# A change to a kernel

A Trainium2 kernel in raw Bass. Each change is traced through the code before it is run; then its result is given, and at the end why.

## The inputs

From the reference program:

~~~python
D_MODEL = 1024
BATCH = 1
SEQ = 512
DEPTH = 2
DEC_BATCH = 8
DEC_SEQ = 1
PAST_LEN = 4096
PAGE_SIZE = 128
N_AB = (DEPTH + 1) // 2
N_C = DEPTH // 2
EPS = 1e-6
D_A = D_MODEL // 2
CONV_W = 31
H_B = 4
D_BV = D_MODEL // 2
D_BK = D_BV // 2
DK_B = D_BK // H_B
DV_B = D_BV // H_B
GATE_RANK = 16
GATE_TAU = 16.0
GLA_CHUNK = 64
D_IN_AB = 2 * D_A + 2 * D_BK + 2 * D_BV + GATE_RANK
H_C = 16
D_NOPE = 64
D_ROPE = 32
D_V = 64
R_Q = 384
R_KV = 256
D_IN_C = R_Q + R_KV + D_ROPE
ROPE_BASE = 10000.0
MLA_SCALE = (D_NOPE + D_ROPE) ** -0.5
Q_BLOCK = 128
H_P = 8
N_KEYS = 128
N_EXPERTS = N_KEYS * N_KEYS
D_KEY = 256
D_HALF = D_KEY // 2
TOPK = 16
PEER_BLOCK = 128
kernel_name = 'hybrid_conv_gla_mla_peer_step'
~~~

The reference program's inputs, by name, type and shape:

~~~text
x_prompt: float32 [1, 512, 1024]
x_sample: float32 [8, 1, 1024]
cache_ckv: float32 [1, 320, 128, 256]
cache_kpe: float32 [1, 320, 128, 32]
state_conv: float32 [1, 8, 30, 512]
state_gla: float32 [1, 8, 4, 64, 128]
page_table: int32 [8, 32]
ab_norm: float32 [1, 1024]
ab_w_in: float32 [1, 1024, 2576]
conv_w: float32 [1, 31, 512]
conv_b: float32 [1, 512]
conv_ln_g: float32 [1, 512]
conv_ln_b: float32 [1, 512]
gla_w_gate: float32 [1, 16, 256]
gla_b_gate: float32 [1, 256]
gla_head_g: float32 [1, 128]
ab_w_out: float32 [1, 1024, 1024]
c_norm: float32 [1, 1024]
c_w_in: float32 [1, 1024, 672]
c_q_norm: float32 [1, 384]
c_kv_norm: float32 [1, 256]
c_w_q_b: float32 [1, 384, 1536]
c_w_uk: float32 [1, 256, 16, 64]
c_w_uv: float32 [1, 256, 16, 64]
c_w_out: float32 [1, 1024, 1024]
ffn_norm: float32 [2, 1024]
peer_w_q: float32 [2, 1024, 2048]
peer_keys: float32 [2, 8, 2, 128, 128]
peer_u: float32 [2, 16384, 1024]
peer_v: float32 [2, 16384, 1024]
final_norm: float32 [1024]
~~~

## The kernel

This version passes the check below. Parts that the changes do not touch are left out, as marked.

~~~python
from contextlib import ExitStack
import numpy as np
import concourse.bass as bass
from concourse import mybir
F32 = mybir.dt.float32
I32 = mybir.dt.int32
U32 = mybir.dt.uint32
ALU = mybir.AluOpType
ACT = mybir.ActivationFunctionType
AX = mybir.AxisListType
D_MODEL, SEQ, DEC_BATCH, PAST_LEN, PAGE = 1024, 512, 8, 4096, 128
EPS = 1e-6
# ... lines 13 to 15 left out
H_C, D_NOPE, D_ROPE, D_V, R_Q, R_KV = 16, 64, 32, 64, 384, 256
D_IN_C = R_Q + R_KV + D_ROPE
ROPE_BASE = 10000.0
MLA_SCALE = (D_NOPE + D_ROPE) ** -0.5
H_P, N_KEYS, D_KEY, D_HALF, TOPK = 8, 128, 256, 128, 16
N_EXPERTS = N_KEYS * N_KEYS
KC = D_MODEL // 128
TOK = SEQ + DEC_BATCH
NT = SEQ // 128
PAD = CONV_W - 1
NEG_MASK = -1.0e30
LEVELS = 7
NP = PAST_LEN // PAGE
# ... lines 29 to 32 left out
def bc(ap, shape):
    return ap.to_broadcast(shape)
# ... lines 35 to 39 left out
    def sem(name):
        made.append(nc.alloc_semaphore(prefix + name))
        return made[-1]
# ... lines 43 to 58 left out
        def sb(name, shape, dt=F32):
            return ctx.enter_context(nc.sbuf_tensor("a_" + name, shape, dt))
        sem = signals(nc, ctx, "a_")
# ... lines 62 to 87 left out
        ones = sb("ones", [128, 128])
        eps = sb("eps", [128, 1])
        masks = sb("masks", [128, LEVELS + 1, 128], I32)
        own_seq = sb("own_seq", [DEC_BATCH, DEC_BATCH])
# ... lines 92 to 123 left out
        half = TOK // 2
# ... lines 125 to 138 left out
        consts, r_gained = sem("consts"), sem("r_gained")
# ... lines 140 to 152 left out
        o_ps, osq_ready, hms_ready, hroot_ready, b_ready, bT_ps, bT_ready = (
            sem("o_ps"), sem("osq_ready"), sem("hms_ready"), sem("hroot_ready"), sem("b_ready"), sem("bT_ps"), sem("bT_ready"))
# ... lines 155 to 642 left out
        def sb(name, shape, dt=F32):
            return ctx.enter_context(nc.sbuf_tensor(f"p{layer}_{name}", shape, dt))
        def psum(name, shape):
            return ctx.enter_context(nc.psum_tensor(f"p{layer}_{name}", shape, F32))
        sem = signals(nc, ctx, f"p{layer}_")
        rows = sb("rows", [128, RING, 2 * D_MODEL])
        w_q = sb("w_q", [128, KC, H_P * D_KEY])
        keysT = sb("keysT", [128, 2 * H_P * N_KEYS])
# ... lines 651 to 653 left out
        iota16 = sb("iota16", [128, TOPK])
        spread = sb("spread", [DEC_BATCH, 128])
        gatherT = sb("gatherT", [128, DEC_BATCH])
        own_k = sb("own_k", [128, TOPK])
# ... lines 658 to 684 left out
        smp = sb("smp", [DEC_BATCH, 2, H_P * TOPK])
# ... lines 686 to 694 left out
        turn = psum("turn", [128, D_MODEL])
        q_bank = psum("q_bank", [128, 512])
        s_bank = psum("s_bank", [128, 512])
        loaded, w_q_first, w_q_in, zeroed = sem("loaded"), sem("w_q_first"), sem("w_q_in"), sem("zeroed")
        sq_ready, root_ready, xn_ready, xT_ps, xT_ready, xcur_ready = (sem("sq_ready"), sem("root_ready"), sem("xn_ready"), sem("xT_ps"), sem("xT_ready"), sem("xcur_ready"))
        q_ps, q_ready, s_ps, s_ready, routed, rel_ready, ex_ready = (sem("q_ps"), sem("q_ready"), sem("s_ps"), sem("s_ready"), sem("routed"), sem("rel_ready"), sem("ex_ready"))
        qT_ps, qT_ready, looked = sem("qT_ps"), sem("qT_ready"), sem("looked")
        rt, inv_ready, gates_ready, gate_copied = sem("rt"), sem("inv_ready"), sem("gates_ready"), sem("gate_copied")
# ... lines 703 to 775 left out
            def exps(m, n):
                act.wait_ge(rel_ready, m + 1)
                nc.scalar.activation(ex[0:n, :], rel[0:n, :], ACT.Exp, accum_out=ex_sum[0:n, :]).then_inc(ex_ready, 1)
# ... lines 779 to 1061 left out
            def scores(m, h, n, first=False):
                if not first:
                    pe.wait_ge(s_ready, m)
                pe.wait_ge(qT_ready, m + 1)
                for c in range(2):
                    last = nc.tensor.matmul(s_bank[0:n, 128 * c:128 * c + 128], qT[:, c, 0:n], keysT[:, bass.ds((2 * h + c) * N_KEYS, N_KEYS)], start=True, stop=True)
                last.then_inc(s_ps, 1)
# ... lines 1069 to 1155 left out
def latent_projections(nc, w, out, ident, x_sb, smp):
    with ExitStack() as ctx:
        def sb(name, shape, dt=F32):
            return ctx.enter_context(nc.sbuf_tensor("c_" + name, shape, dt))
        sem = signals(nc, ctx, "c_")
# ... lines 1161 to 1163 left out
        w_uv = sb("w_uv", [128, 2, H_C * D_V])
# ... lines 1165 to 1168 left out
        cos2 = sb("cos2", [128, NT + 1, D_ROPE])
        sin2 = sb("sin2", [128, NT + 1, D_ROPE])
        eps = sb("eps", [128, 1])
        causal = sb("causal", [128, 128])
# ... lines 1173 to 1178 left out
        ckv = sb("ckv", [128, 2, R_KV])
        ckvT = sb("ckvT", [128, 2, 128])
# ... lines 1181 to 1192 left out
        sums = sb("sums", [128, H_C])
        oT = rot[:, :, :, :].rearrange("p b h d -> p (b h d)").rearrange("p (k n) -> p k n", k=KC)
        ps = [ctx.enter_context(nc.psum_tensor(f"c_ps{i}", [128, 1024], F32)) for i in range(4)]
        small_in, w_in_in, wqb_in, wuk_in, wout_in = sem("small_in"), sem("w_in_in"), sem("wqb_in"), sem("wuk_in"), sem("wout_in")
        consts, sq_ready, root_ready, dve_step, xs_ready, xT_ps, xT_ready, z_ps = (sem("consts"), sem("sq_ready"), sem("root_ready"), sem("dve_step"), sem("xs_ready"), sem("xT_ps"), sem("xT_ready"), sem("z_ps"))
        zsq_ready, zroot_ready, lat_ready, latT_ps, cqT_ready, ckvT_ready = (sem("zsq_ready"), sem("zroot_ready"), sem("lat_ready"), sem("latT_ps"), sem("cqT_ready"), sem("ckvT_ready"))
        q_ps, q_ready, k_ps, k_used, v_ps, v_ready, rope_ready, qT_ps, qT_act, qT_dve = (sem("q_ps"), sem("q_ready"), sem("k_ps"), sem("k_used"), sem("v_ps"), sem("v_ready"), sem("rope_ready"), sem("qT_ps"), sem("qT_act"), sem("qT_dve"))
        s_ps, max_ready, neg_ready, p_ready, pT_ps, pT_ready, o_ps, o_ready, oT_ps, oT_ready, y_ps, y_used = (sem(n) for n in (
# ... lines 1201 to 1205 left out
        def _(sp):
# ... lines 1207 to 1214 left out
            for t in range(NT + 1):
# ... lines 1216 to 1221 left out
                sp.dma_start(ckv_dst, ckv[0:n, t % 2, :]).then_inc(stores, 16)
                sp.dma_start(kpe_dst, kz[0:n, t % 2, 64:96]).then_inc(stores, 16)
                sp.wait_ge(stores, 32 * (t + 1))
        @block.gpsimd
# ... lines 1226 to 1231 stand in the diff
                n = rows_of(t)
                if t:
                    act.wait_ge(xs_ready, t)
                if t >= 2:
                    act.wait_ge(oT_ps, t - 1)
# ... lines 1237 to 1243 stand in the diff
                act.wait_ge(z_ps, t + 1)
                junk = q[0:n, :, :].rearrange("p h d -> p (h d)")
                nc.scalar.activation(junk[:, 512:512 + R_Q], ps[0][0:n, 0:R_Q], ACT.Square, scale=R_Q ** -0.5, accum_out=rstd2[0:n, 0:1])
                nc.scalar.activation(junk[:, 1024:1024 + R_KV], ps[0][0:n, 512:512 + R_KV], ACT.Square, scale=R_KV ** -0.5, accum_out=rstd2[0:n, 1:2]).then_inc(zsq_ready, 1)
                act.wait_ge(zsq_ready, t + 1)
                nc.scalar.activation(rstd2[0:n, :], rstd2[0:n, :], ACT.Sqrt, bias=eps[0:n, :]).then_inc(zroot_ready, 1)
# ... lines 1250 to 1270 left out
                for h in range(H_C):
# ... lines 1272 to 1277 left out
                    nc.scalar.activation(prob[:, i % 2, 0:keys], ps[0][:, 512 * (i % 2):512 * (i % 2) + keys], ACT.Exp, scale=MLA_SCALE,
                                         bias=nmax[:, 1, i % 2:i % 2 + 1], accum_out=sums[:, h:h + 1]).then_inc(p_ready, 1)
# ... lines 1280 to 1282 left out
        def _(dve):
# ... lines 1284 to 1288 left out
            def rotate(dst, src, n, heads, t, tmp):
                c = bc(cos2[0:n, t, :].unsqueeze(1), [n, heads, D_ROPE])
                nc.vector.tensor_tensor(tmp[0:n, 1, 0:heads, 0:16], src[:, :, 16:32], bc(sin2[0:n, t, 0:16].unsqueeze(1), [n, heads, 16]), ALU.mult)
                nc.vector.tensor_tensor(tmp[0:n, 1, 0:heads, 16:32], src[:, :, 0:16], bc(sin2[0:n, t, 16:32].unsqueeze(1), [n, heads, 16]), ALU.mult)
# ... lines 1293 to 1299 stand in the diff
                step(nc.vector.reciprocal(rstd[0:n, :], rstd[0:n, :]))
                nc.vector.tensor_scalar(xs[0:n, :], x_sb[0:n, t, :], rstd[0:n, :], None, ALU.mult).then_inc(xs_ready, 1)
            def turn_in(t):
                n = rows_of(t)
                dve.wait_ge(xT_ps, t + 1)
                nc.vector.tensor_tensor(xT[:, :, 0:n], ps[3][:, :].rearrange("p (k n) -> p k n", k=KC)[:, :, 0:n], bc(norm_col[:].unsqueeze(2), [128, KC, n]), ALU.mult).then_inc(xT_ready, 1)
            scale_rows(0)
            turn_in(0)
            for t in range(NT + 1):
# ... lines 1309 to 1319 left out
                if t:
                    dve.wait_ge(y_ps, t)
                    nc.vector.tensor_tensor(x_sb[:, t - 1, :], x_sb[:, t - 1, :], ps[2][:, :], ALU.add).then_inc(y_used, 1)
                dve.wait_ge(latT_ps, t + 1)
                nc.vector.tensor_tensor(cqT[:, :, 0:n], ps[3][:, 0:384].rearrange("p (c n) -> p c n", c=3)[:, :, 0:n], bc(qn_col[:].unsqueeze(2), [128, 3, n]), ALU.mult).then_inc(cqT_ready, 1)
                if t < NT:
                    dve.wait_ge(k_ps, t + 1)
                    nc.vector.tensor_copy(kT[0:64, 0:8, cols_of(t)], ps[3][0:64, :].rearrange("p (h n) -> p h n", h=8)).then_inc(k_used, 1)
                    nc.vector.tensor_copy(kT[0:64, 8:16, cols_of(t)], ps[2][0:64, :].rearrange("p (h n) -> p h n", h=8)).then_inc(k_used, 1)
# ... lines 1329 to 1335 stand in the diff
                    nc.vector.tensor_copy(smp["qp"][:], bc(q[0:n, :, 64:96].unsqueeze(2), [n, H_C, 4, D_ROPE]))
# ... lines 1337 to 1341 left out
                def turn_out(i):
                    dve.wait_ge(pT_ps, i + 1)
                    if i >= 2:
                        dve.wait_ge(o_ps, i - 1)
                    nc.vector.tensor_copy(probT[:, i % 2, 0:keys], ps[1][:, 512 * (i % 2):512 * (i % 2) + keys]).then_inc(pT_ready, 1)
# ... lines 1347 to 1367 left out
        def _(pe):
# ... lines 1369 to 1374 left out
            def project(t, part):
                n = rows_of(t)
                at, lo, hi = ((0, 0, R_Q), (512, R_Q, D_IN_C))[part]
# ... lines 1378 to 1387 left out
            for t in range(NT + 1):
# ... lines 1389 to 1426 left out
                def scores(h):
                    i = H_C * t + h
                    if h >= 2:
                        pe.wait_ge(p_ready, i - 1)
                    dst = ps[0][:, 512 * (i % 2):512 * (i % 2) + keys]
                    nc.tensor.matmul(dst, qT[:, h, :], kT[:, h, 0:keys], start=True, stop=False)
                    nc.tensor.matmul(dst[:, 128 * t:128 * t + 128], ident[:], causal[:], start=False, stop=True).then_inc(s_ps, 1)
                def turn(h):
# ... lines 1435 to 1441 left out
                def weighted(h):
                    i = H_C * t + h
                    pe.wait_ge(pT_ready, i + 1)
                    for b in range(t + 1):
                        last = nc.tensor.matmul(ps[2][:, 64 * h:64 * h + 64], probT[:, i % 2, 128 * b:128 * b + 128], v[:, b, 64 * h:64 * h + 64], start=(b == 0), stop=(b == t))
                    last.then_inc(o_ps, 1)
# ... lines 1448 to 1464 left out
                pe.wait_ge(wout_in, 16)
# ... lines 1466 to 1469 left out
def latent_sample(nc, w, ident, x_sb, smp):
    B, NQ = DEC_BATCH, 4
    BUFS = 3
# ... lines 1473 to 1491 stand in the diff
            return past[:, b % BUFS, slot // KEYS_8, at:at + n]
# ... lines 1493 to 1547 stand in the diff
                    pool.wait_ge(o_ps, b - BUFS + 1)
                for g in range(PIECES):
                    nc.gpsimd.indirect_dma_start(out=past[:, b % BUFS, g, :], out_offset=None, in_=w["cache_rows"],
                                                 in_offset=bass.IndirectOffsetOnAxis(ap=row_ids[:, PIECES * b + g:PIECES * b + g + 1], axis=0)
                                                 ).then_inc(past_in[b % BUFS][g], 16)
        @block.scalar
        def _(act):
            nc.scalar.copy(kp_self[:], smp["kpeT"][64:96, :]).then_inc(kps_ready, 1)
# ... lines 1556 to 1580 stand in the diff
        def _(dve):
            dve.wait_ge(table_in, 48)
# ... lines 1583 to 1651 stand in the diff
        def _(pe):
            pe.wait_ge(table_ready, 1)
            nc.tensor.matmul(m_bank[:, 256:256 + NB], spread[:], table_f[:], start=True, stop=True).then_inc(ids_ps, 1)
# ... lines 1655 to 1658 left out
            last.then_inc(qnT_ps, 1)
            for h in range(H_C):
# ... lines 1661 to 1772 stand in the diff
            last.then_inc(y_ps, 1)
# ... lines 1774 to 1780 stand in the diff
        gain = ctx.enter_context(nc.sbuf_tensor("f_gain", [128, D_MODEL], F32))
        eps = ctx.enter_context(nc.sbuf_tensor("f_eps", [128, 1], F32))
        sq = ctx.enter_context(nc.sbuf_tensor("f_sq", [128, D_MODEL], F32))
        rstd = ctx.enter_context(nc.sbuf_tensor("f_rstd", [128, NT + 1], F32))
        sem = signals(nc, ctx, "f_")
        gain_in, eps_set, sq_ready, root_ready, inv_ready, y_ready, y_out = (sem(n) for n in (
# ... lines 1787 to 1792 left out
        def _(sp):
            sp.dma_start(gain[:], w["final_norm"].unsqueeze(0).to_broadcast([128, D_MODEL])).then_inc(gain_in, 16)
            for t in range(NT + 1):
                sp.wait_ge(y_ready, t + 1)
                dst = out["y_prompt"][0, 128 * t:128 * t + 128, :] if t < NT else out["y_sample"][:, 0, :]
# ... lines 1798 to 1819 left out
def constants():
    p = np.arange(128)
    masks = np.zeros((128, LEVELS + 1, 128), np.int32)
# ... lines 1823 to 1829 left out
    inv = np.power(np.float32(ROPE_BASE), -np.arange(D_ROPE // 2, dtype=np.float32) / np.float32(D_ROPE // 2)).astype(np.float32)
    ang = (pos[:, :, None] * inv).astype(np.float32)
    cos, sin = np.cos(ang).astype(np.float32), np.sin(ang).astype(np.float32)
# ... lines 1833 to 1839 stand in the diff
            "gatherT": (p[:, None] // TOPK == np.arange(DEC_BATCH)[None, :]).astype(np.float32),
# ... lines 1841 to 1860 left out
def program(nc, w, out):
    with ExitStack() as ctx:
        ident = ctx.enter_context(nc.sbuf_tensor("ident", [128, 128], F32))
        x_sb = ctx.enter_context(nc.sbuf_tensor("x_sb", [128, NT + 1, D_MODEL], F32))
        x_in = ctx.enter_context(nc.semaphore("x_in"))
        with nc.Block() as block:
            @block.sync
            def _(sp):
                sp.dma_start(ident[:], w["ident"]).then_inc(x_in, 16)
                for t in range(NT):
                    sp.dma_start(x_sb[:, t, :], w["x_prompt"][0, 128 * t:128 * t + 128, :]).then_inc(x_in, 16)
                sp.dma_start(x_sb[0:DEC_BATCH, NT, :], w["x_sample"][:, 0, :]).then_inc(x_in, 16)
# ... lines 1873 to 1875 left out
        with ExitStack() as odd:
            smp = sample_buffers(nc, odd)
            latent_projections(nc, w, out, ident, x_sb, smp)
# ... lines 1879 to 1885 stand in the diff
         "new_conv_prompt": (1, 1, PAD, D_A), "new_conv_sample": (1, DEC_BATCH, PAD, D_A),
# ... lines 1887 to 1892 left out
    arrays.update((k, a) for k, a in constants().items() if k in _USED)
    arrays.update((k, f()) for k, f in laid_out({n: np.asarray(a) for n, a in inputs.items()}).items() if k in _USED)
# ... lines 1895 to 1900 left out
~~~

## The check

Each version is built for the chip and then run in the instruction-level simulator with its race detector on. The run must end, and the outputs must be finite and agree with the reference within bounds. A version can fail by a data race, a semaphore race, a deadlock, NaN or inf, wrong values, a read of memory that it has not written, or a refusal by the build. The simulator fills memory that was never written with NaN and refuses most reads of bytes that still belong to an earlier tile.

## Change 1, to the kernel above

~~~diff
--- before.py
+++ after.py
@@ -1226,6 +1226,7 @@
         def _(pool):
             nc.gpsimd.memset(eps[:], EPS).then_inc(consts, 1)
             nc.gpsimd.memset(kz[:], 0.0).then_inc(consts, 1)
+            nc.gpsimd.memset(smp["ckv"][:], 0.0).then_inc(consts, 1)
         @block.scalar
         def _(act):
             def mean_square(t):
@@ -1237,7 +1238,7 @@
                 nc.scalar.activation(o[0:n, :], x_sb[0:n, t, :], ACT.Square, scale=D_MODEL ** -0.5, accum_out=rstd[0:n, :]).then_inc(sq_ready, 1)
                 act.wait_ge(sq_ready, t + 1)
                 nc.scalar.activation(rstd[0:n, :], rstd[0:n, :], ACT.Sqrt, bias=eps[0:n, :]).then_inc(root_ready, 1)
-            act.wait_ge(consts, 2)
+            act.wait_ge(consts, 3)
             mean_square(0)
             for t in range(NT + 1):
                 n = rows_of(t)
@@ -1293,7 +1294,7 @@
                 step(nc.vector.tensor_tensor(tmp[0:n, 0, 0:heads, :], src, c, ALU.mult))
                 return nc.vector.tensor_tensor(dst, tmp[0:n, 0, 0:heads, :], tmp[0:n, 1, 0:heads, :], ALU.add)
             dve.wait_ge(small_in, 16 * N_SMALL)
-            dve.wait_ge(consts, 2)
+            dve.wait_ge(consts, 3)
             def scale_rows(t):
                 n = rows_of(t)
                 dve.wait_ge(root_ready, t + 1)
@@ -1329,7 +1330,7 @@
                 dve.wait_ge(q_ready, 2 * (t + 1))
                 if t == NT:
                     dve.wait_ge(lat_ready, NT + 1)
-                    nc.vector.tensor_copy(smp["ckv"][:], ckv[0:n, t % 2, :])
+                    nc.vector.tensor_copy(smp["ckv"][0:n], ckv[0:n, t % 2, :])
                     rotate(q[0:n, :, 64:96], q[0:n, :, 64:96], n, H_C, t, rot).then_inc(rope_ready, 1)
                     dve.wait_ge(rope_ready, t + 1)
                     nc.vector.tensor_copy(smp["qn"][:], q[0:n, :, 0:64])
@@ -1473,19 +1474,27 @@
     KEYS_8 = 8
     PIECES = NP // KEYS_8
     NB = B * PIECES
+    G = NP // NQ
+    M = 2 * H_C
+    KEYS = NQ * 128
+    TURNS = G + 2
+    CKV_BUFS = 6
     with ExitStack() as ctx:
         def sb(name, shape, dt=F32):
             return ctx.enter_context(nc.sbuf_tensor("d_" + name, shape, dt))
         sem = signals(nc, ctx, "d_")
-        w_ukT = sb("w_ukT", [128, H_C // 2, R_KV])
-        w_uv = sb("w_uv", [128, 2, H_C * D_V])
+        w_up = sb("w_up", [128, 2 * H_C * D_V])
+        w_ukT = w_up[:, :].rearrange("p (h r) -> p h r", h=H_C // 2)
+        w_uv = w_up[:, :].rearrange("p (c n) -> p c n", c=2)
         table = sb("table", [KEYS_8, NB], I32)
         table_f = sb("table_f", [KEYS_8, NB])
         spread = sb("spread", [KEYS_8, 128])
         part = sb("part", [128, 1])
         row_ids = sb("row_ids", [128, NB], I32)
         four = sb("four", [128, NQ])
-        ones = sb("ones", [128, 128])
+        fold = sb("fold", [128, 128])
+        fold_h = sb("fold_h", [128, H_C])
+        one = sb("one", [1, 1])
         past = sb("past", [128, BUFS, PIECES, KEYS_8 * (R_KV + D_ROPE)])
         def latent(b, slot, c=None):
             at, n = (R_KV * (slot % KEYS_8), R_KV) if c is None else (R_KV * (slot % KEYS_8) + 128 * c, 128)
@@ -1493,55 +1502,77 @@
         W_OUT_IN = (B - 3) % BUFS
         w_out = past[:, W_OUT_IN].rearrange("p s r -> p (s r)")[:, 0:KC * D_MODEL].rearrange("p (k n) -> p k n", k=KC)
         qnT = sb("qnT", [128, H_C // 2, B])
-        qlT = sb("qlT", [128, 2, B, H_C])
-        qpT = sb("qpT", [128, B, NQ, H_C])
-        qp_self = sb("qp_self", [32, B, H_C])
+        qlT = sb("qlT", [128, 2, B, M])
+        qpT = sb("qpT", [128, B, NQ, M])
+        qp_self = sb("qp_self", [32, B, M])
         kp_self = sb("kp_self", [32, B])
-        self_s = sb("self_s", [1, B * H_C])
-        self_row = sb("self_row", [1, B, R_KV])
-        ckvT = sb("ckvT", [128, 2, NQ * 2 * 128])
-        kpeT = sb("kpeT", [128, NP // NQ, 128])
-        sc = sb("sc", [128, 2, NP + 1, H_C])
-        m1 = sb("m1", [128, H_C])
-        mx = sb("mx", [H_C, 1])
-        dmx = sb("dmx", [H_C, H_C])
-        sums = sb("sums", [128, H_C])
-        inv = sb("inv", [H_C, 1])
-        o_n = sb("o_n", [H_C, R_KV])
+        self_s = sb("self_s", [128, B, B])
+        ckvT = sb("ckvT", [128, CKV_BUFS, 2, KEYS])
+        kpeT = sb("kpeT", [128, G, 128])
+        sc = sb("sc", [128, 2 * KEYS])
+        self_e = sb("self_e", [128, 128])
+        pT = sb("pT", [128, G, 128])
+        self_pT = sb("self_pT", [128, M])
+        m1 = sb("m1", [128, 2])
+        mx = sb("mx", [1, M])
+        nmx = sb("nmx", [1, 4, M])
+        nbias = sb("nbias", [128, 1])
+        sums = sb("sums", [128, 2])
+        total = sb("total", [128, 1])
+        inv = sb("inv", [128, 1])
+        o_n = sb("o_n", [128, R_KV])
         olT = sb("olT", [128, 2, H_C, B])
         oT = sb("oT", [128, KC, B])
         turn = [ctx.enter_context(nc.psum_tensor(f"d_turn{i}", [128, 1024], F32)) for i in range(2)]
-        s_bank = ctx.enter_context(nc.psum_tensor("d_s", [128, 512], F32))
+        s_bank = ctx.enter_context(nc.psum_tensor("d_s", [128, 2 * KEYS], F32))
         m_bank = ctx.enter_context(nc.psum_tensor("d_m", [128, 512], F32))
-        o_bank = [ctx.enter_context(nc.psum_tensor(f"d_o{i}", [128, 512], F32)) for i in range(2)]
-        loaded, wout_in, table_in, consts = sem("loaded"), sem("wout_in"), sem("table_in"), sem("consts")
+        o_bank = ctx.enter_context(nc.psum_tensor("d_o", [128, 2 * R_KV], F32))
+        m1_row, bias_col, total_cols = m_bank[0:1, 0:128], m_bank[:, 128:129], m_bank[:, 132:134]
+        fold_out, self_turned = m_bank[:, 192:192 + 2 * H_C], m_bank[:, 256:384]
+        def group(j):
+            return slice(M * j, M * j + M)
+        def buf(g):
+            return ckvT[:, g % CKV_BUFS]
+        loaded, uv_in, wout_in, table_in, consts = sem("loaded"), sem("uv_in"), sem("wout_in"), sem("table_in"), sem("consts")
         table_ready, ids_ps, ids_ready = sem("table_ready"), sem("ids_ps"), sem("ids_ready")
         past_in = [[sem(f"past_in{b}_{g}") for g in range(PIECES)] for b in range(BUFS)]
-        qnT_ps, qnT_ready, ql_ps, ql_ready, qp_ps, qp_ready, self_ps, self_ready, row_in, kps_ready = (sem(n) for n in (
-            "qnT_ps", "qnT_ready", "ql_ps", "ql_ready", "qp_ps", "qp_ready", "self_ps", "self_ready", "row_in", "kps_ready"))
-        kpeT_ps, kpeT_ready, turn_ps, turn_act, turn_dve, turn_used, sc_ready = (sem(n) for n in (
-            "kpeT_ps", "kpeT_ready", "turn_ps", "turn_act", "turn_dve", "turn_used", "sc_ready"))
-        self_put, m1_ready, m1T_ps, mx_ready, dmx_ready, mb_ps, rel_ready, p_ready, sum_ready, sumb_ps, inv_ready, o_ps, o_used, masked, olT_ps, olT_ready = (sem(n) for n in (
-            "self_put", "m1_ready", "m1T_ps", "mx_ready", "dmx_ready", "mb_ps", "rel_ready", "p_ready", "sum_ready", "sumb_ps", "inv_ready", "o_ps", "o_used", "masked", "olT_ps", "olT_ready"))
+        qnT_ps, qnT_ready, ql_ps, ql_ready, qp_ps, qp_ready, self_ps, self_ready, kps_ready = (sem(n) for n in (
+            "qnT_ps", "qnT_ready", "ql_ps", "ql_ready", "qp_ps", "qp_ready", "self_ps", "self_ready", "kps_ready"))
+        turn_ps, turn_act, turn_dve, s_ps = sem("turn_ps"), sem("turn_act"), sem("turn_dve"), sem("s_ps")
+        max_ready, m1_ready, m1T_ps, mx_ready, nmx_ready, bias_ps, bias_ready, e_ready, self_e_ready = (sem(n) for n in (
+            "max_ready", "m1_ready", "m1T_ps", "mx_ready", "nmx_ready", "bias_ps", "bias_ready", "e_ready", "self_e_ready"))
+        self_turn_ps, self_pT_ready, total_ps, total_ready, inv_ready, o_ps, o_used, fold_ps, olT_ready = (sem(n) for n in (
+            "self_turn_ps", "self_pT_ready", "total_ps", "total_ready", "inv_ready", "o_ps", "o_used", "fold_ps", "olT_ready"))
         oT_ps, oT_ready, y_ps, y_used = sem("oT_ps"), sem("oT_ready"), sem("y_ps"), sem("y_used")
         block = ctx.enter_context(nc.Block())
-        G = NP // NQ
-        RELATIVE_AT = 3
+        KPE, PT = 0, 7
+        GROUP_TURN = (1, 2, 3, 4, 5, 6, 8, 9)
+        def turn_count(i, b):
+            return TURNS * b + i + (b == 0 and i < PT)
+        def turned(i, b):
+            return (turn_act, TURNS // 2 * b + i // 2 + (b == 0 and i < PT)) if i % 2 else (turn_dve, TURNS // 2 * b + i // 2 + 1)
+        def weights_use(b):
+            return (PT, b + 1) if b + 1 < B else (0, B)
+        def weights_turned(b):
+            return turned(PT, b + 1) if b + 1 < B else (turn_act, TURNS // 2 * B)
         @block.sync
         def _(sp):
             sp.dma_start(table[:], w["page_cols"]).then_inc(table_in, 16)
             sp.dma_start(spread[:], w["spread"]).then_inc(table_in, 16)
             sp.dma_start(part[:], w["sixteenth"]).then_inc(table_in, 16)
-            sp.dma_start(w_ukT[:], w["w_ukT"]).then_inc(loaded, 16)
+            sp.dma_start(w_ukT, w["w_ukT"]).then_inc(loaded, 16)
             sp.dma_start(four[:], w["four"]).then_inc(loaded, 16)
-            sp.dma_start(self_row[:].rearrange("a b r -> a (b r)"), smp["ckv"][:]).then_inc(row_in, 16)
-            sp.dma_start(w_uv[:], w["c_w_uv"][0].rearrange("(k p) h n -> p k (h n)", p=128)).then_inc(wout_in, 16)
+            sp.dma_start(fold[:], w["fold"]).then_inc(loaded, 16)
+            sp.dma_start(fold_h[:], w["fold_h"]).then_inc(loaded, 16)
+            sp.wait_ge(ql_ps, 1)
+            sp.dma_start(w_uv, w["c_w_uv"][0].rearrange("(k p) h n -> p k (h n)", p=128)).then_inc(uv_in, 16)
             sp.wait_ge(o_ps, B - 2)
             sp.dma_start(w_out, w["c_w_out"][0].rearrange("(k p) n -> p k n", p=128)).then_inc(wout_in, 16)
         @block.gpsimd
         def _(pool):
-            nc.gpsimd.memset(ones[:], 1.0).then_inc(consts, 1)
-            nc.gpsimd.memset(sc[:, :, NP, :], NEG_MASK).then_inc(consts, 1)
+            nc.gpsimd.memset(one[:], 1.0).then_inc(consts, 1)
+            nc.gpsimd.memset(self_s[:], NEG_MASK).then_inc(consts, 1)
+            nc.gpsimd.memset(self_e[:], 0.0).then_inc(consts, 1)
             pool.wait_ge(ids_ready, 1)
             for b in range(B):
                 if b >= BUFS:
@@ -1556,25 +1587,40 @@
             act.wait_ge(qnT_ps, 1)
             nc.scalar.copy(qnT[:].rearrange("p h b -> p (h b)"), m_bank[:, 0:64]).then_inc(qnT_ready, 1)
             act.wait_ge(ql_ps, 1)
-            for odd in range(2):
-                nc.scalar.copy(qlT[:].rearrange("p c b (a o) -> p o c a b", o=2)[:, odd], turn[0][:, 512 * odd:512 * odd + 128].rearrange("p (c a b) -> p c a b", c=2, a=8)).then_inc(ql_ready, 1)
-            act.wait_ge(self_ps, 1)
-            nc.scalar.copy(self_s[:], m_bank[0:1, 0:B * H_C]).then_inc(self_ready, 1)
+            for twin in range(2):
+                for odd in range(2):
+                    nc.scalar.copy(qlT[:, :, :, H_C * twin:H_C * twin + H_C].rearrange("p c b (a o) -> p o c a b", o=2)[:, odd],
+                                   turn[0][:, 512 * odd:512 * odd + 128].rearrange("p (c a b) -> p c a b", c=2, a=8)).then_inc(ql_ready, 1)
+            act.wait_ge(consts, 3)
+            def page_out(b, g):
+                act.wait_ge(turn_ps, turn_count(GROUP_TURN[g], b))
+                nc.scalar.copy(buf(g).rearrange("p c n -> p (c n)"), turn[1][:, :]).then_inc(turn_act, 1)
             def exps(b):
-                act.wait_ge(rel_ready, b + 1)
-                nc.scalar.activation(sc[:, b % 2], sc[:, b % 2], ACT.Exp, scale=MLA_SCALE).then_inc(p_ready, 1)
+                act.wait_ge(bias_ps, b + 1)
+                nc.scalar.copy(nbias[:], bias_col).then_inc(bias_ready, 1)
+                act.wait_ge(bias_ready, b + 1)
+                if b:
+                    act.wait_ge(total_ps, b)
+                    act.wait_ge(self_turn_ps, b)
+                    act.wait_ge(turn_ps, turn_count(*weights_use(b - 1)))
+                nc.scalar.activation(sc[:], s_bank[:, :], ACT.Exp, bias=nbias[:], scale=MLA_SCALE, accum_out=sums[:, 0:1]).then_inc(e_ready, 1)
+                nc.scalar.activation(self_e[:, 0:B], self_s[:, b, :], ACT.Exp, bias=nbias[:], scale=MLA_SCALE, accum_out=sums[:, 1:2]).then_inc(self_e_ready, 1)
+            def weights_out(b):
+                act.wait_ge(turn_ps, turn_count(*weights_use(b)))
+                nc.scalar.copy(pT[:].rearrange("p g n -> p (g n)"), turn[1][:, :]).then_inc(turn_act, 1)
+                act.wait_ge(self_turn_ps, b + 1)
+                nc.scalar.copy(self_pT[:], self_turned[:, 0:M]).then_inc(self_pT_ready, 1)
             for b in range(B):
-                act.wait_ge(kpeT_ps, b + 1)
-                nc.scalar.copy(kpeT[:].rearrange("p g n -> p (g n)"), turn[0][:, :]).then_inc(kpeT_ready, 1)
-                for g in range(1, G, 2):
-                    i = b * G + g
-                    act.wait_ge(turn_ps, i + 1)
-                    if i >= 2:
-                        act.wait_ge(turn_used, i - 1)
-                    nc.scalar.copy(ckvT[:, i % 2, :], turn[1 - i % 2][:, :]).then_inc(turn_act, 1)
-                    if b and g == RELATIVE_AT:
-                        exps(b - 1)
+                page_out(b, 0)
+                page_out(b, 2)
+                if b:
+                    exps(b - 1)
+                page_out(b, 4)
+                if b:
+                    weights_out(b - 1)
+                page_out(b, 7)
             exps(B - 1)
+            weights_out(B - 1)
             act.wait_ge(oT_ps, 1)
             nc.scalar.copy(oT[:].rearrange("p k b -> p (k b)"), m_bank[:, 0:64]).then_inc(oT_ready, 1)
         @block.vector
@@ -1583,69 +1629,67 @@
             nc.vector.tensor_copy(table_f[:], table[:]).then_inc(table_ready, 1)
             dve.wait_ge(ids_ps, 1)
             nc.vector.tensor_scalar(row_ids[:], m_bank[:, 256:256 + NB], 128.0 / KEYS_8, part[:], ALU.mult, ALU.add).then_inc(ids_ready, 1)
-            dve.wait_ge(loaded, 32)
+            dve.wait_ge(loaded, 64)
             dve.wait_ge(qp_ps, 1)
             src = turn[1][:, 0:128].rearrange("p (h b) -> p b h", b=B)
-            nc.vector.tensor_copy(qp_self[:], src[0:32]).then_inc(qp_ready, 1)
-            nc.vector.tensor_tensor(qpT[:], bc(src.unsqueeze(2), [128, B, NQ, H_C]), bc(four[:].unsqueeze(1).unsqueeze(3), [128, B, NQ, H_C]), ALU.mult).then_inc(qp_ready, 1)
+            for twin in range(2):
+                at = slice(H_C * twin, H_C * twin + H_C)
+                nc.vector.tensor_copy(qp_self[:, :, at], src[0:32]).then_inc(qp_ready, 1)
+                nc.vector.tensor_tensor(qpT[:, :, :, at], bc(src.unsqueeze(2), [128, B, NQ, H_C]), bc(four[:].unsqueeze(1).unsqueeze(3), [128, B, NQ, H_C]), ALU.mult).then_inc(qp_ready, 1)
+            dve.wait_ge(consts, 3)
+            dve.wait_ge(self_ps, 1)
+            nc.vector.tensor_copy(self_s[0:M].rearrange("p a b -> p (a b)")[:, 0:B * B:B + 1], m_bank[0:M, 0:B]).then_inc(self_ready, 1)
             dve.wait_ge(self_ready, 1)
-            dve.wait_ge(consts, 2)
+            def rope_out(b):
+                dve.wait_ge(turn_ps, turn_count(KPE, b))
+                nc.vector.tensor_copy(kpeT[:].rearrange("p g n -> p (g n)"), turn[0][:, :]).then_inc(turn_dve, 1)
+            def page_out(b, g):
+                dve.wait_ge(turn_ps, turn_count(GROUP_TURN[g], b))
+                nc.vector.tensor_copy(buf(g).rearrange("p c n -> p (c n)"), turn[0][:, :]).then_inc(turn_dve, 1)
+            def partial_max(b):
+                dve.wait_ge(s_ps, 2 * (b + 1))
+                nc.vector.tensor_reduce(m1[:, 0:1], s_bank[:, :], AX.X, ALU.max).then_inc(max_ready, 1)
+                dve.wait_ge(max_ready, b + 1)
+                if b:
+                    dve.wait_ge(m1T_ps, b)
+                nc.vector.tensor_tensor(m1[:, 1:2], m1[:, 0:1], self_s[:, b, b:b + 1], ALU.max).then_inc(m1_ready, 1)
             def largest(b):
                 dve.wait_ge(m1T_ps, b + 1)
-                nc.vector.tensor_reduce(mx[:], m_bank[0:H_C, 0:128], AX.X, ALU.max).then_inc(mx_ready, 1)
+                nc.vector.tensor_reduce(mx[:], m1_row.rearrange("p (j h) -> p h j", j=4), AX.X, ALU.max).then_inc(mx_ready, 1)
                 dve.wait_ge(mx_ready, b + 1)
-                nc.vector.tensor_scalar(dmx[:], ident[0:H_C, 0:H_C], mx[:], None, ALU.mult).then_inc(dmx_ready, 1)
-            def relative(b):
-                dve.wait_ge(mb_ps, b + 1)
-                nc.vector.tensor_tensor(sc[:, b % 2], sc[:, b % 2], bc(m_bank[:, 256:256 + H_C].unsqueeze(1), [128, NP + 1, H_C]), ALU.subtract).then_inc(rel_ready, 1)
-            def partial_sums(b):
-                dve.wait_ge(p_ready, b + 1)
-                nc.vector.tensor_reduce(sums[:], sc[:, b % 2].rearrange("p g h -> p h g"), AX.X, ALU.add).then_inc(sum_ready, 1)
+                if b:
+                    dve.wait_ge(bias_ps, b)
+                nc.vector.tensor_scalar(nmx[:], bc(mx[:].unsqueeze(1), [1, 4, M]), -MLA_SCALE, None, ALU.mult).then_inc(nmx_ready, 1)
             def normed(b):
-                dve.wait_ge(sumb_ps, b + 1)
-                nc.vector.reciprocal(inv[:], m_bank[0:H_C, 288:289]).then_inc(inv_ready, 1)
+                dve.wait_ge(total_ps, b + 1)
+                nc.vector.tensor_reduce(total[:], total_cols, AX.X, ALU.add).then_inc(total_ready, 1)
+                dve.wait_ge(total_ready, b + 1)
+                nc.vector.reciprocal(inv[:], total[:]).then_inc(inv_ready, 1)
                 dve.wait_ge(inv_ready, b + 1)
                 dve.wait_ge(o_ps, b + 1)
-                nc.vector.tensor_scalar(o_n[:], o_bank[b % 2][0:H_C, 0:R_KV], inv[:], None, ALU.mult).then_inc(o_used, 1)
-            def turned_out(b):
-                dve.wait_ge(olT_ps, b + 1)
-                nc.vector.tensor_copy(olT[:, :, :, b], o_bank[b % 2][:, R_KV:R_KV + 2 * H_C].rearrange("p (c h) -> p c h", c=2)).then_inc(olT_ready, 1)
+                if b:
+                    dve.wait_ge(fold_ps, b)
+                nc.vector.tensor_scalar(o_n[:], o_bank[:, 0:R_KV], inv[:], None, ALU.mult).then_inc(o_used, 1)
+            def folded(b):
+                dve.wait_ge(fold_ps, b + 1)
+                nc.vector.tensor_copy(olT[:, :, :, b], fold_out.rearrange("p (c h) -> p c h", c=2)).then_inc(olT_ready, 1)
             for b in range(B):
-                for g in range(0, G, 2):
-                    i = b * G + g
-                    dve.wait_ge(turn_ps, i + 1)
-                    if i >= 2:
-                        dve.wait_ge(turn_used, i - 1)
-                    nc.vector.tensor_copy(ckvT[:, i % 2, :], turn[1 - i % 2][:, :]).then_inc(turn_dve, 1)
-                    if b and g == 0:
-                        largest(b - 1)
-                    if b and g == 2:
-                        relative(b - 1)
-                    if b >= 2 and g == 4:
-                        normed(b - 2)
-                    if b and g == 4:
-                        partial_sums(b - 1)
-                    if b >= 2 and g == 6:
-                        turned_out(b - 2)
-                dve.wait_ge(turn_used, G * (b + 1))
-                own = sc[:, b % 2]
+                rope_out(b)
+                page_out(b, 1)
                 if b >= 2:
-                    dve.wait_ge(o_ps, b - 1)
-                nc.vector.tensor_copy(own[:, 0:NP, :].rearrange("p g h -> p (g h)"), s_bank[:, :]).then_inc(sc_ready, 1)
-                if b >= 2:
-                    nc.vector.memset(own[:, NP, :], NEG_MASK).then_inc(masked, 1)
-                    dve.wait_ge(masked, b - 1)
-                nc.vector.tensor_copy(own[0:1, NP, :], self_s[:, H_C * b:H_C * b + H_C]).then_inc(self_put, 1)
-                dve.wait_ge(self_put, b + 1)
-                dve.wait_ge(sc_ready, b + 1)
-                nc.vector.tensor_reduce(m1[:], own.rearrange("p g h -> p h g"), AX.X, ALU.max).then_inc(m1_ready, 1)
+                    folded(b - 2)
+                if b:
+                    largest(b - 1)
+                page_out(b, 3)
+                page_out(b, 5)
+                page_out(b, 6)
+                if b:
+                    normed(b - 1)
+                partial_max(b)
+            folded(B - 2)
             largest(B - 1)
-            relative(B - 1)
-            normed(B - 2)
-            partial_sums(B - 1)
-            turned_out(B - 2)
             normed(B - 1)
-            turned_out(B - 1)
+            folded(B - 1)
             dve.wait_ge(y_ps, 1)
             nc.vector.tensor_tensor(x_sb[0:B, NT, :], x_sb[0:B, NT, :], turn[0][0:B, :], ALU.add).then_inc(y_used, 1)
         @block.tensor
@@ -1661,112 +1705,140 @@
                 last = nc.tensor.transpose(turn[1][:, 8 * h:8 * h + 8], smp["qp"][:, h].rearrange("p a d -> p (a d)"), ident[0:B, 0:B])
             last.then_inc(qp_ps, 1)
             pe.wait_ge(qnT_ready, 1)
-            pe.wait_ge(loaded, 32)
+            pe.wait_ge(loaded, 64)
             for h in range(H_C):
                 rows = slice(64 * (h % 2), 64 * (h % 2) + 64)
                 for c in range(2):
                     at = 512 * (h % 2) + 64 * c + 8 * (h // 2)
                     last = nc.tensor.matmul(turn[0][:, at:at + 8], w_ukT[rows, h // 2, 128 * c:128 * c + 128], qnT[rows, h // 2, :], start=True, stop=True)
             last.then_inc(ql_ps, 1)
-            pe.wait_ge(ql_ready, 2)
-            pe.wait_ge(qp_ready, 2)
+            pe.wait_ge(ql_ready, 4)
+            pe.wait_ge(qp_ready, 4)
             pe.wait_ge(kps_ready, 1)
             for b in range(B):
-                dst = m_bank[0:1, H_C * b:H_C * b + H_C]
+                dst = m_bank[0:M, b:b + 1]
                 for c in range(2):
-                    nc.tensor.matmul(dst, smp["ckvT"][:, c, b:b + 1], qlT[:, c, b, :], start=(c == 0), stop=False)
-                last = nc.tensor.matmul(dst, kp_self[:, b:b + 1], qp_self[:, b, :], start=False, stop=True)
+                    nc.tensor.matmul(dst, qlT[:, c, b, :], smp["ckvT"][:, c, b:b + 1], start=(c == 0), stop=False)
+                last = nc.tensor.matmul(dst, qp_self[:, b, :], kp_self[:, b:b + 1], start=False, stop=True)
             last.then_inc(self_ps, 1)
             pe.wait_ge(self_ready, 1)
-            pe.wait_ge(row_in, 16)
-            pe.wait_ge(consts, 1)
-            def spread_max(b):
-                pe.wait_ge(dmx_ready, b + 1)
-                nc.tensor.matmul(m_bank[:, 256:256 + H_C], ones[0:H_C, :], dmx[:], start=True, stop=True).then_inc(mb_ps, 1)
-            def turn_max(b):
-                pe.wait_ge(m1_ready, b + 1)
-                nc.tensor.transpose(m_bank[0:H_C, 0:128], m1[:], ident[:]).then_inc(m1T_ps, 1)
-            def weighted(b, first, end):
-                if first == 0:
-                    pe.wait_ge(p_ready, b + 1)
-                    if b >= 2:
-                        pe.wait_ge(olT_ready, b - 1)
-                for p in range(first, end):
-                    nc.tensor.matmul(o_bank[b % 2][0:H_C, 0:R_KV], sc[:, b % 2, p, :], latent(b, p), start=(p == 0), stop=False)
-                if end < NP:
-                    return
-                nc.tensor.matmul(o_bank[b % 2][0:H_C, 0:R_KV], sc[0:1, b % 2, NP, :], self_row[:, b, :], start=False, stop=True).then_inc(o_ps, 1)
-                pe.wait_ge(sum_ready, b + 1)
-                pe.wait_ge(rel_ready, min(b + 2, B))
-                nc.tensor.matmul(m_bank[0:H_C, 288:289], sums[:], ones[:, 0:1], start=True, stop=True).then_inc(sumb_ps, 1)
-            def turn_out(b):
-                pe.wait_ge(o_used, b + 1)
-                for c in range(2):
-                    last = nc.tensor.transpose(o_bank[b % 2][:, R_KV + H_C * c:R_KV + H_C * c + H_C], o_n[:, 128 * c:128 * c + 128], ident[0:H_C, 0:H_C])
-                last.then_inc(olT_ps, 1)
-            for b in range(B):
-                def turn_pages(g):
-                    i = b * G + g
-                    if g >= 1 or b:
-                        j = i - 2
-                        if g == 1:
-                            pe.wait_ge(kpeT_ready, b + 1)
-                        if j >= 0:
-                            pe.wait_ge(turn_act if j % 2 else turn_dve, j // 2 + 1)
-                    for p in range(NQ):
-                        for c in range(2):
-                            last = nc.tensor.transpose(turn[1 - i % 2][:, 256 * p + 128 * c:256 * p + 128 * c + 128], latent(b, NQ * g + p, c), ident[:])
-                    last.then_inc(turn_ps, 1)
-                def group_scores(g):
-                    i = b * G + g
-                    pe.wait_ge(turn_act if i % 2 else turn_dve, i // 2 + 1)
-                    at = NQ * H_C * g
-                    nc.tensor.matmul(s_bank[:, at:at + NQ * H_C], kpeT[:, g, :], qpT[:, b].rearrange("p a h -> p (a h)"), start=True, stop=False)
-                    for p in range(NQ):
-                        for c in range(2):
-                            last = nc.tensor.matmul(s_bank[:, at + H_C * p:at + H_C * p + H_C], ckvT[:, i % 2, 256 * p + 128 * c:256 * p + 128 * c + 128], qlT[:, c, b, :],
-                                                    start=False, stop=(c == 1 and p == NQ - 1))
-                    last.then_inc(turn_used, 1)
-                if b:
-                    pe.wait_ge(turn_act, b * G // 2)
+            pe.wait_ge(consts, 3)
+            def turn_free(i, b):
+                before = i - 4 if b == 0 and i == PT + 2 else i - 2
+                if before >= 0:
+                    pe.wait_ge(*turned(before, b))
+                elif b:
+                    pe.wait_ge(*turned(before + TURNS, b - 1))
+            def turn_rope(b):
+                turn_free(KPE, b)
                 for g in range(G):
                     if g % 2 == 0:
                         pe.wait_ge(past_in[b % BUFS][g // 2], 16 * (b // BUFS + 1))
-                    last = nc.tensor.transpose(turn[0][:, 128 * g:128 * g + 128], past[:, b % BUFS, g // 2, KEYS_8 * R_KV + 128 * (g % 2):KEYS_8 * R_KV + 128 * (g % 2) + 128], ident[:])
-                last.then_inc(kpeT_ps, 1)
-                turn_pages(0)
+                    at = KEYS_8 * R_KV + 128 * (g % 2)
+                    last = nc.tensor.transpose(turn[0][:, 128 * g:128 * g + 128], past[:, b % BUFS, g // 2, at:at + 128], ident[:])
+                last.then_inc(turn_ps, 1)
+            def turn_pages(b, g):
+                i = GROUP_TURN[g]
+                turn_free(i, b)
+                for c in range(2):
+                    for a in range(NQ):
+                        last = nc.tensor.transpose(turn[i % 2][:, KEYS * c + 128 * a:KEYS * c + 128 * a + 128], latent(b, NQ * g + a, c), ident[:])
+                last.then_inc(turn_ps, 1)
+            def scores(b, half):
+                for g in range(4 * half, 4 * half + 4):
+                    pe.wait_ge(*turned(GROUP_TURN[g], b))
+                pe.wait_ge(*turned(KPE, b))
+                if b:
+                    pe.wait_ge(e_ready, b)
+                for c in range(2):
+                    for j in range(4):
+                        nc.tensor.matmul(s_bank[group(j), KEYS * half:KEYS * half + KEYS], qlT[:, c, b, :], buf(4 * half + j)[:, c, :], start=(c == 0), stop=False)
+                for a in range(NQ):
+                    for j in range(4):
+                        at = KEYS * half + 128 * a
+                        last = nc.tensor.matmul(s_bank[group(j), at:at + 128], qpT[:, b, a, :], kpeT[:, 4 * half + j, :], start=False, stop=(a == NQ - 1))
+                last.then_inc(s_ps, 1)
+            def turn_max(b):
+                pe.wait_ge(m1_ready, b + 1)
+                if b:
+                    pe.wait_ge(olT_ready, b)
+                nc.tensor.transpose(m1_row, m1[:, 1:2], ident[:]).then_inc(m1T_ps, 1)
+            def spread_max(b):
+                pe.wait_ge(nmx_ready, b + 1)
+                if b:
+                    pe.wait_ge(bias_ready, b)
+                nc.tensor.matmul(bias_col, nmx[:].rearrange("p j h -> p (j h)"), one[:], start=True, stop=True).then_inc(bias_ps, 1)
+            def turn_weights(b):
+                turn_free(*((PT, b + 1) if b + 1 < B else (1, B)))
+                pe.wait_ge(e_ready, b + 1)
+                for q in range(G):
+                    last = nc.tensor.transpose(turn[1][:, 128 * q:128 * q + 128], sc[:, 128 * q:128 * q + 128], ident[:])
+                last.then_inc(turn_ps, 1)
+                pe.wait_ge(self_e_ready, b + 1)
+                if b:
+                    pe.wait_ge(self_pT_ready, b)
+                nc.tensor.transpose(self_turned, self_e[:], ident[:]).then_inc(self_turn_ps, 1)
+            def total_sums(b):
+                pe.wait_ge(self_pT_ready, b + 1)
+                nc.tensor.matmul(total_cols, fold[:], sums[:], start=True, stop=True).then_inc(total_ps, 1)
+            def weighted(b):
+                pe.wait_ge(*weights_turned(b))
+                pe.wait_ge(self_pT_ready, b + 1)
+                if b:
+                    pe.wait_ge(o_used, b)
+                for q in range(G):
+                    for j in range(4):
+                        slot = NQ * (4 * (q // 4) + j) + q % 4
+                        nc.tensor.matmul(o_bank[group(j), 0:R_KV], pT[:, q, group(j)], latent(b, slot), start=(q == 0), stop=(q == G - 1 and j > 0))
+                nc.tensor.matmul(o_bank[group(0), 0:R_KV], self_pT[:], smp_rows(b), start=False, stop=True).then_inc(o_ps, 1)
+            def smp_rows(b):
+                return smp["ckv"][:]
+            def fold_heads(b):
+                pe.wait_ge(o_used, b + 1)
+                if b:
+                    pe.wait_ge(olT_ready, b)
+                for c in range(2):
+                    last = nc.tensor.matmul(fold_out[:, H_C * c:H_C * c + H_C], o_n[:, 128 * c:128 * c + 128], fold_h[:], start=True, stop=True)
+                last.then_inc(fold_ps, 1)
+            for b in range(B):
+                turn_rope(b)
+                turn_pages(b, 0)
+                if b >= 2:
+                    fold_heads(b - 2)
+                turn_pages(b, 1)
                 if b:
                     turn_max(b - 1)
-                pe.wait_ge(kpeT_ready, b + 1)
+                turn_pages(b, 2)
+                turn_pages(b, 3)
                 if b:
-                    pe.wait_ge(sc_ready, b)
-                for g in range(G):
-                    if g + 1 < G:
-                        turn_pages(g + 1)
-                    group_scores(g)
-                    if b and g == 1:
-                        spread_max(b - 1)
-                    if b >= 2 and g < 4:
-                        weighted(b - 2, 16 + 4 * g, 20 + 4 * g)
-                    if b and g >= 4:
-                        weighted(b - 1, 4 * g - 16, 4 * g - 12)
-                    if b >= 2 and g == 5:
-                        turn_out(b - 2)
+                    spread_max(b - 1)
+                turn_pages(b, 4)
+                turn_pages(b, 5)
+                scores(b, 0)
+                if b:
+                    turn_weights(b - 1)
+                turn_pages(b, 6)
+                turn_pages(b, 7)
+                if b:
+                    total_sums(b - 1)
+                    weighted(b - 1)
+                scores(b, 1)
+            fold_heads(B - 2)
             turn_max(B - 1)
-            weighted(B - 2, 16, 28)
             spread_max(B - 1)
-            weighted(B - 2, 28, NP)
-            weighted(B - 1, 0, NP)
-            turn_out(B - 2)
-            turn_out(B - 1)
+            turn_weights(B - 1)
+            total_sums(B - 1)
+            weighted(B - 1)
+            fold_heads(B - 1)
             pe.wait_ge(olT_ready, B)
-            pe.wait_ge(wout_in, 32)
+            pe.wait_ge(uv_in, 16)
             for h in range(H_C):
                 rows = slice(64 * (h % 2), 64 * (h % 2) + 64)
                 for c in range(2):
                     last = nc.tensor.matmul(m_bank[rows, 8 * (h // 2):8 * (h // 2) + 8], w_uv[:, c, 64 * h:64 * h + 64], olT[:, c, h, :], start=(c == 0), stop=(c == 1))
             last.then_inc(oT_ps, 1)
             pe.wait_ge(oT_ready, 1)
+            pe.wait_ge(wout_in, 16)
             for n in range(2):
                 for k in range(KC):
                     last = nc.tensor.matmul(turn[0][0:B, 512 * n:512 * n + 512], oT[:, k, :], w_out[:, k, 512 * n:512 * n + 512], start=(k == 0), stop=(k == KC - 1))
@@ -1774,7 +1846,7 @@
 def sample_buffers(nc, ctx):
     def sb(name, shape):
         return ctx.enter_context(nc.sbuf_tensor("smp_" + name, shape, F32))
-    return {"ckv": sb("ckv", [DEC_BATCH, R_KV]), "ckvT": sb("ckvT", [128, 2, DEC_BATCH]), "kpeT": sb("kpeT", [96, DEC_BATCH]),
+    return {"ckv": sb("ckv", [128, R_KV]), "ckvT": sb("ckvT", [128, 2, DEC_BATCH]), "kpeT": sb("kpeT", [96, DEC_BATCH]),
             "qn": sb("qn", [DEC_BATCH, H_C, D_NOPE]), "qp": sb("qp", [DEC_BATCH, H_C, 4, D_ROPE])}
 def final_norm(nc, w, out, x_sb):
     with ExitStack() as ctx:
@@ -1833,7 +1905,9 @@
     return {"cos2": np.concatenate([cos, cos], axis=2), "sin2": np.concatenate([-sin, sin], axis=2),
             "causal": np.where(p[None, :] <= p[:, None], 0.0, NEG_MASK).astype(np.float32),
             "four": (p[:, None] // D_ROPE == np.arange(4)[None, :]).astype(np.float32),
-            "ident": np.eye(128, dtype=np.float32), "level_masks": masks,
+            "ident": np.eye(128, dtype=np.float32),
+            "fold": (p[:, None] % 32 == p[None, :] % 32).astype(np.float32),
+            "fold_h": (p[:, None] % 32 == np.arange(H_C)[None, :]).astype(np.float32), "level_masks": masks,
             "own_seq": np.eye(DEC_BATCH, dtype=np.float32),
             "iota16": np.tile(np.arange(TOPK, dtype=np.float32), (128, 1)),
             "spread": (p[None, :] // TOPK == np.arange(DEC_BATCH)[:, None]).astype(np.float32),
@@ -1879,7 +1953,7 @@
             latent_sample(nc, w, ident, x_sb, smp)
         peer_layer(nc, w, 1, ident, x_sb)
         final_norm(nc, w, out, x_sb)
-_USED = ['ab_norm_cols', 'ab_w_in', 'ab_w_out', 'c_kv_norm', 'c_norm_cols', 'c_w_in', 'c_w_out', 'c_w_q_b', 'c_w_uk', 'c_w_uv', 'cache_rows', 'causal', 'chan_cols', 'conv_w_cols', 'cos2', 'ffn_norm', 'final_norm', 'four', 'gate_b_cols', 'gatherT', 'gla_head_g', 'gla_w_gate', 'ident', 'iota16', 'keysT', 'level_masks', 'own_k', 'own_seq', 'page_cols', 'peer_uv0', 'peer_uv1', 'peer_w_q', 'q_norm_cols', 'sin2', 'sixteenth', 'spread', 'state_conv', 'state_conv_cols', 'state_gla', 'w_ukT', 'x_prompt', 'x_sample']
+_USED = ['ab_norm_cols', 'ab_w_in', 'ab_w_out', 'c_kv_norm', 'c_norm_cols', 'c_w_in', 'c_w_out', 'c_w_q_b', 'c_w_uk', 'c_w_uv', 'cache_rows', 'causal', 'chan_cols', 'conv_w_cols', 'cos2', 'ffn_norm', 'final_norm', 'fold', 'fold_h', 'four', 'gate_b_cols', 'gatherT', 'gla_head_g', 'gla_w_gate', 'ident', 'iota16', 'keysT', 'level_masks', 'own_k', 'own_seq', 'page_cols', 'peer_uv0', 'peer_uv1', 'peer_w_q', 'q_norm_cols', 'sin2', 'sixteenth', 'spread', 'state_conv', 'state_conv_cols', 'state_gla', 'w_ukT', 'x_prompt', 'x_sample']
 _OUTS = {"y_prompt": (1, SEQ, D_MODEL), "y_sample": (DEC_BATCH, 1, D_MODEL),
          "new_ckv_prompt": (1, 1, SEQ, R_KV), "new_kpe_prompt": (1, 1, SEQ, D_ROPE),
          "new_ckv_sample": (1, DEC_BATCH, 1, R_KV), "new_kpe_sample": (1, DEC_BATCH, 1, D_ROPE),
~~~

### Trace

1. Hunks in order.
- Projection pool: a third `consts` increment, memset of `smp["ckv"]`. Act and dve waits go from 2 to 3.
- `smp["ckv"][0:n]` replaces the whole-tile copy.
- `latent_sample` buffers: `w_up` shared by `w_ukT` and `w_uv`; heads doubled (`M` = 32); six `ckvT` buffers; one `o_bank`; `s_bank` of two banks; `m_bank` cut into five regions; new semaphores.
- sync: `fold`, `fold_h` loads, `w_uv` load behind `ql_ps`. pool: three memsets.
- act, dve, pe: new schedules of ten turns per sequence.
- `smp["ckv"]` grows to 128 partitions; `fold` and `fold_h` join the constants and `_USED`.

2. Does the copy into `smp["ckv"][0:n]` race with the memset? dve waits `consts` 3, the total of three pool increments. Rows 8..127 stay zero, written before the weighted matmul reads them. Any PE wait on `consts` in this function is in left-out lines; PE reads none of the memset rows there in printed lines.

3. Space. PSUM: turn 2+2 banks, `s_bank` 2, `m_bank` 1, `o_bank` 1, exactly 8. SBUF per partition: `past` 110592, `ckvT` 6·2·512·4 = 24576, `w_up` 8192, `kpeT`, `sc`, `pT`, `qpT` 4096 each, `qlT` 2048, the rest about 7.3 KB, so about 168.5 KB; `ident`, `x_sb` and `smp` add 34.4 KB. The sum is near 202900 bytes, against about 212992 usable by the Trainium skill's SBUF page. It fits.

4. Is `w_up` overwritten while still read? `w_uv` is loaded after `sp.wait_ge(ql_ps, 1)`, which sits on the last matmul reading `w_ukT`. Final use waits `uv_in` 16. `loaded` has four DMAs, and all waits ask for 64.

5. Turn counts. b=0 has no turn 7: turns 0..6 give `turn_ps` 1..7, turn 8 gives 8, turn 9 gives 9. `turn_count(0,0)` = 1, `(8,0)` = 8, `(9,0)` = 9. b=1 turn 0 is the tenth and the formula gives 10; turn 7 gives 17. The last is `(0,8)` = 80 = 9+70+1. `turned`: act at b=0 copies turns 1, 3, 5, 9, and the formula gives 1, 2, 3, 4; b=1 turn 1 gives 5, turn 7 gives 8; the last is 40 = 4+35+1. dve: b=0 turns 0, 2, 4, 6, 8 give 1..5. `turn_free(9,0)` falls back to turn 5, the preceding odd one; `(0,b)` goes to turn 8 of b-1; `(1,8)` goes to turn 9 of b=7. All agree with the copy order in act (groups 0, 2, 4, weights, 7) and dve (rope, 1, 3, 5, 6).

6. Do six `ckvT` buffers suffice? Groups 6 and 7 overwrite buffers 0 and 1, read by `scores(b, 0)`. dve waits turn 8, whose transposes PE issues after `scores(b, 0)`; matmuls complete in program order per the TensorE page, so that count covers the reads. Group 0 of b+1 waits a turn issued after `scores(b, 1)`. `kpeT` likewise. `scores` itself waits for each group's copy, and `e_ready` b frees `s_bank`.

7. Are interleaved accumulations in one bank harmful? `s_bank[group(j), ...]` goes to partitions 32j, four different quadrants, each with its own `start`; half 0 and half 1 are different banks. The skill's PSUM page makes the zero region bank × quadrants, so one group's start does not clear another's. `o_bank` uses the same quadrants, ending with the self term in group 0. The `m_bank[0:M, b:b+1]` groups finish one after another, so clearing only bits does no harm.

8. `m_bank` conflicts, middle trip b=3. PE writes `fold_out` (1), and dve `folded(1)` reads it; `turn_max(2)` waits `olT_ready` 2. dve `largest(2)` reads; `spread_max(2)` waits `nmx_ready` 3. act copies the bias; the `self_turned` write waits `self_e_ready` 3, later on act. act reads `self_turned`; `total_sums` waits `self_pT_ready` 3. dve reads `total_cols`; the next write, `fold_heads(2)`, waits `o_used` 3, behind that read on dve. No two engines overlap, and each reader hands on before the next.

9. Deadlock, b=3. PE `turn_max(2)` needs `m1_ready` 3, from dve's end of trip 2 after `scores(2,1)`; `olT_ready` 2 needs `fold_ps` 2, issued earlier by PE, needing `o_used` 2 from `normed(1)` in dve trip 2. `scores(3,0)` needs `exps(2)`, which act reaches after groups 0 and 2 and `bias_ps` 3, already issued. `turn_weights(2)` needs act's turn 5, then turn 9 needs `weights_out(2)`, whose `pT` copy needs only turn 7. `normed(2)` waits `total_ps` 3 and `o_ps` 3, both before `scores(3,1)` and dependent on act and on `o_used` 2. Tail: `folded(6)`, `turn_max(7)`, `exps(7)`, weights, `normed(7)`, `fold_heads(7)` line up. The first trip skips the `b` guards.

10. Overwrites: `sc` waits turn 7's count, `self_e` waits `self_turn_ps`, `sums` waits `total_ps`, `nmx` waits `bias_ps`, `m1[:, 1:2]` waits `m1T_ps`, `o_n` waits `fold_ps`. `nbias` is rewritten after `weights_out` waited `self_turn_ps`, issued after `self_e_ready`. `pT` and `self_pT` are rewritten after a turn issued behind the previous `weighted`. `past` waits `o_ps` b-2, with o_ps now after all reads of that buffer; `w_out` in buffer 2 waits `o_ps` 6, the end of b=5.

11. Values. Score row 32j+h, column 512·half+128a holds slot 4(4·half+j)+a; `weighted` uses `NQ * (4 * (q // 4) + j) + q % 4` with q = 4·half+a, the same. The diagonal slice `0:64:9` has eight elements, matching `m_bank[0:M, 0:B]`. Other rows keep -1e30, so exp gives 0 and the self term counts once. `fold` sums p % 32, leaving twin heads apart; `fold_h` takes only h < 16. The bias is -scale times the maximum over four groups with the self score. Twin halves of `qlT` and `qpT` are all written, with `ql_ready` 4 and `qp_ready` 4 awaited.

12. Operand rules: the bias matmul has K=1, M=128, N=1; the column transpose writes [1,128]; output partitions start at 0, 32, 64, 96, which the TensorE page allows; N is at most 512. dve takes one PSUM input at most. gpsimd touches SBUF only. The new `fold` names are in `constants()` and `_USED`.

13. No fault is found. The riskiest new access is the reuse of `m_bank` by five regions and three engines, closed by `pe.wait_ge(olT_ready, b)`, `nmx_ready`, `self_e_ready`, `self_pT_ready` and `o_used`. What remains open is the builder's acceptance of the stepped slice and any detector strictness on PE order. The forecast is a pass.

Verdict before the run: it passes the check (chance of passing: 83 in 100).

### Result

The version passed the check. It also gave the right result on a Trainium2 chip.

## Why change 1 passed

A near version failed with a data race:

~~~text
PsumBankConflict: PSUM bank conflict (core 0): PE WRITE(d_m) and the earlier Activation READ(d_m) both use PSUM bank 6, partitions 0-31, and nothing orders them: the earlier instruction is Activation instruction #643 and engine PE is only synchronized with Activation instructions through #642.
Prior Instruction I-6847 : ACT TensorCopy wait:S[d_self_turn_ps]>=1 out=[dt.float32@d_self_pT_set:[[32, 128], [1, 32]]] in=[dt.float32@d_m_set+256:[[512, 128], [1, 32]]]  update:S[d_self_pT_ready]++1
[cut]
~~~

From that version to this one (the hunks that bear on the fault; 5 others are left out):

~~~diff
--- before.py
+++ after.py
@@ -1778,18 +1780,16 @@
                 nc.tensor.transpose(self_turned, self_e[:], ident[:]).then_inc(self_turn_ps, 1)
             def total_sums(b):
-                if b:
-                    pe.wait_ge(total_ready, b)
+                pe.wait_ge(self_pT_ready, b + 1)
                 nc.tensor.matmul(total_cols, fold[:], sums[:], start=True, stop=True).then_inc(total_ps, 1)
             def weighted(b):
                 pe.wait_ge(*weights_turned(b))
                 pe.wait_ge(self_pT_ready, b + 1)
-                if b >= 2:
-                    pe.wait_ge(o_used, b - 1)
-                at = slice(R_KV * (b % 2), R_KV * (b % 2) + R_KV)
+                if b:
+                    pe.wait_ge(o_used, b)
                 for q in range(G):
                     for j in range(4):
                         slot = NQ * (4 * (q // 4) + j) + q % 4
-                        nc.tensor.matmul(o_bank[group(j), at], pT[:, q, group(j)], latent(b, slot), start=(q == 0), stop=(q == G - 1 and j > 0))
-                nc.tensor.matmul(o_bank[group(0), at], self_pT[:], smp_rows(b), start=False, stop=True).then_inc(o_ps, 1)
+                        nc.tensor.matmul(o_bank[group(j), 0:R_KV], pT[:, q, group(j)], latent(b, slot), start=(q == 0), stop=(q == G - 1 and j > 0))
+                nc.tensor.matmul(o_bank[group(0), 0:R_KV], self_pT[:], smp_rows(b), start=False, stop=True).then_inc(o_ps, 1)
             def smp_rows(b):
                 return smp["ckv"][:]
~~~

The easiest place to break is `m_bank`: one bank holds `m1_row`, `bias_col`, `total_cols`, `fold_out` and `self_turned`, used by PE, Activation and DVE. The columns are disjoint, but the PSUM page states that a bank conflict goes by bank and 32-partition quadrant, not by address. So a PE write to `total_cols` must not overlap Activation's read of `self_turned`.

In this version `total_sums` begins with `pe.wait_ge(self_pT_ready, b + 1)`, met only when that copy has completed. The near version had there only `pe.wait_ge(total_ready, b)`, under `if b:`, which orders PE against DVE's previous reduction.

Its message names the Activation copy out of `d_m_set+256`, waiting `d_self_turn_ps` >= 1, so b = 0; the PE write is likely `total_sums(0)`. PE was synchronized one Activation instruction short, through #642. That fits: before `total_sums(0)`, turn 9 of trip 1 waits for the `pT` copy, the instruction just ahead of the `self_pT` copy. The later wait in `weighted` came too late for the write.

Dropping the `total_ready` wait is safe: PE's `fold_heads(b - 1)` waits `o_used` b, after DVE's read of `total_cols`, before `total_sums(b)`.

The trace in hindsight. The forecast was right. Step 8 decided it: it followed all the `m_bank` regions through trip 3 and closed the conflict with `self_pT_ready` 3, the very wait the near version lacked in `total_sums`. Step 3 is false in "the rest about 7.3 KB": the printed small tiles add up to 6676 bytes. With 161792 for the large ones that gives 168468, so its totals of 168.5 KB and 202900 hold. The counts in steps 4 to 6 and 9 to 11 recount correctly, including `turn_ps` 80 and `turn_act` 40. The two doubts left in step 13, acceptance of the stepped slice and the detector's view of PE order, are settled by the pass. The chip run separately gave the right result.

To carry over. When several results are packed into one PSUM bank, check each write against the last read by every other engine in the same bank and quadrant, even at other columns. The wait must stand before that write and cover that reader's completion, for instance by its own increment or that of a later compute instruction of its engine, not only the instruction before it.
